# A change to a kernel

A Trainium2 kernel in raw Bass. Each change is traced through the code before it is run; then its result is given, and at the end why.

## The inputs

From the reference program:

~~~python
D_MODEL = 1024
BATCH = 1
SEQ = 512
DEPTH = 2
DEC_BATCH = 8
DEC_SEQ = 4
PAST_LEN = 4096
PAGE_SIZE = 128
N_MIXERS = 2
N_RET_LAYERS = (DEPTH + 1) // 2
N_DN_LAYERS = DEPTH // 2
RET_HEADS = 4
RET_DK = D_MODEL // RET_HEADS
RET_DV = 2 * RET_DK
RET_QW = RET_HEADS * RET_DK
RET_VW = RET_HEADS * RET_DV
RET_IN = 2 * RET_QW + 2 * RET_VW
RET_CHUNK = 128
DN_QK_HEADS = 8
DN_V_HEADS = 16
DN_DK = 128
DN_DV = 128
DN_QW = DN_QK_HEADS * DN_DK
DN_VW = DN_V_HEADS * DN_DV
DN_CONV_CH = 2 * DN_QW + DN_VW
DN_IN = DN_CONV_CH + DN_VW + 2 * DN_V_HEADS
DN_CONV_W = 4
DN_CHUNK = 64
N_EXPERTS = 16
N_GROUPS = 4
EXPERTS_PER_GROUP = N_EXPERTS // N_GROUPS
TOP_K = 2
GROUP_SCORE_K = 2
D_EXPERT = D_MODEL // 4
N_MOD = 6
ALPHA = (2.0 * DEPTH) ** 0.25
BETA_INIT = (8.0 * DEPTH) ** -0.25
LN_EPS = 1e-5
F32 = jnp.float32
kernel_name = "hybrid_retention_gdn_groupmoe_step"
~~~

The reference program's inputs, by name, type and shape:

~~~text
x_prompt: float32 [1, 512, 1024]
x_sample: float32 [8, 4, 1024]
state_ret: float32 [1, 8, 4, 256, 512]
state_dn: float32 [1, 8, 16, 128, 128]
state_conv: float32 [1, 8, 3, 4096]
c_prompt: float32 [1, 1024]
c_sample: float32 [8, 1024]
w_ada: float32 [2, 1024, 6144]
b_ada: float32 [2, 6144]
ln_g: float32 [2, 2, 1024]
ln_b: float32 [2, 2, 1024]
ret_w_in: float32 [1, 1024, 6144]
ret_gn_g: float32 [1, 512]
ret_w_out: float32 [1, 2048, 1024]
dn_w_in: float32 [1, 1024, 6176]
dn_conv_w: float32 [1, 4, 4096]
dn_a_log: float32 [1, 16]
dn_dt_bias: float32 [1, 16]
dn_norm_g: float32 [1, 128]
dn_w_out: float32 [1, 2048, 1024]
router_w: float32 [1024, 16]
router_b: float32 [16]
moe_w_gu: float32 [2, 16, 1024, 512]
moe_w_down: float32 [2, 16, 256, 1024]
~~~

## The kernel

This version passes the check below. Parts that the changes do not touch are left out, as marked.

~~~python
from contextlib import ExitStack
import numpy as np
import concourse.bass as bass
from concourse import mybir
F32 = mybir.dt.float32
I32 = mybir.dt.int32
U32 = mybir.dt.uint32
ALU = mybir.AluOpType
ACT = mybir.ActivationFunctionType
AX = mybir.AxisListType
P = 128
D = 1024
KD = D // P
SEQ, DECB, DECL = 512, 8, 4
NPT = SEQ // P
NS = DECB * DECL
NTOK = SEQ + NS
NT = NPT + 1
NMOD = 6
MODW = NMOD * D
W = 512
HEADS = 4
DK, DV = 256, 512
NE = 16
DE = 256
RING = 3
# ... lines 27 to 29 left out
MAXT = (2 * NTOK) // P + NE
# ... lines 31 to 35 left out
class Chain:
    def __init__(self, eng, sem):
        self.eng, self.sem, self.n = eng, sem, 0
    def mark(self, ins):
        self.n += 1
        ins.then_inc(self.sem, 1)
        return self.n
    def __call__(self, ins):
        self.mark(ins)
        self.eng.wait_ge(self.sem, self.n)
class Core:
# ... lines 47 to 53 stand in the diff
        self.ring = self.sb(ctx, "ring", [P, RING, KD, W])
        self.ps = [ctx.enter_context(nc.psum_tensor(f"bank{i}", [P, W], F32)) for i in range(8)]
# ... lines 56 to 83 stand in the diff
    def __enter__(self):
        return self
    def sem(self, name):
        s = self.core.nc.alloc_semaphore(f"{self.name}_{name}")
        self.sems.append(s)
        return s
    def pool_sem(self, name):
        return self.core.nc.alloc_semaphore(f"{self.name}_{name}")
    def sb(self, name, shape, dt=F32):
        return self.core.sb(self.ctx, f"{self.name}_{name}", shape, dt)
    def __exit__(self, *exc):
        if exc[0] is None:
# ... lines 96 to 103 left out
            self.ctx.close()
        return False
def setup_and_modulation(core):
    nc, d = core.nc, core.dram
# ... lines 108 to 205 stand in the diff
    sp.dma_start(to[0:NS, 1, :], d["mod"][1:1 + DECB, cols].unsqueeze(1).broadcast_to([DECB, DECL, D])
                 ).then_inc(sem, 16)
def sample_parts(pe, core, bank, w):
    for k in range(KD):
        j = k % 4
        last = pe.matmul(bank[NS * j:NS * (j + 1), :], core.hT[:, k, SEQ:NTOK], core.ring[:, w % RING, k, :],
                         start=(k < 4), stop=(k >= 4), skip_group_check=True)
# ... lines 213 to 216 left out
        last = pe.transpose(core.ps[banks[k // 4]][:, (k % 4) * n:(k % 4 + 1) * n],
                            src[0:n, k * P:(k + 1) * P], core.ident[0:n, 0:n])
    return last
def keep_turned(act, core, t, banks, done, dst=None):
    n = rows(t)
    for half in range(2):
        to = core.hT[:, 4 * half:4 * half + 4, tok(t)] if dst is None else dst[:, 4 * half:4 * half + 4, 0:n]
        act.activation(to, core.ps[banks[half]][:, 0:4 * n].rearrange("p (k n) -> p k n", k=4),
                       ACT.Copy).then_inc(done, 1)
def first_features(core):
    nc, d = core.nc, core.dram
    with Stage(core, "in") as st:
        x = st.sb("x", [P, NT, D])
        shift, scale = st.sb("shift", [P, 2, D]), st.sb("scale", [P, 2, D])
        x_in, vec_in, steps, h_done, turned, kept = (st.sem(n) for n in (
# ... lines 232 to 261 left out
def retention(core):
    nc, d = core.nc, core.dram
    ps = core.ps
    H = HEADS
    UNITS = 3 * NT
    with Stage(core, "ret") as st:
# ... lines 268 to 289 left out
        parts = st.sb("parts", [P, W])
# ... lines 291 to 297 left out
        def taken(u):
            h, r = u // UNITS, u % UNITS
            if r < 2 * NT:
                return s["vg_taken"], 2 * NT * h + r + 1
            return s["qk_taken"], NT * h + r - 2 * NT + 1
# ... lines 303 to 317 left out
        with nc.Block() as block:
            @block.sync
            def _(sp):
                for to, name in ((cos, "c_cos"), (sin, "c_sin"), (dec, "c_dec"), (qdec, "c_qdec"), (kdec, "c_kdec"),
                                 (sdec, "c_sdec"), (seqmask, "c_seqmask")):
                    sp.dma_start(to[:], d[name]).then_inc(s["consts"], 16)
                sp.dma_start(dec_s[:], d["c_dec_s"]).then_inc(s["consts"], 16)
                sp.dma_start(kdec_s[:], d["c_kdec_s"]).then_inc(s["consts"], 16)
                sp.dma_start(gn[:], d["ret_gn_g"].broadcast_to([P, DV])).then_inc(s["consts"], 16)
                sp.wait_ge(s["zeroed"], 1)
                for i in range(MINT, MAXT):
                    sp.dma_start(d["y_rows"][P * i:P * (i + 1), :], og[:].rearrange("p a n -> p (a n)")
                                 ).then_inc(s["zeros_out"], 16)
                for i in range(MAXT):
# ... lines 332 to 339 stand in the diff
                        sp.wait_ge(s[f"ss_out{n % 2}"], 16 * (n // 2))
                    sp.dma_start(Ss[:, n % 2], d["state_ret"][0, b, h].rearrange("(a p) v -> p a v", p=P)
                                 ).then_inc(s[f"ss_in{n % 2}"], 16)
                def step(what, h, i):
# ... lines 344 to 350 left out
                    if what == "seq":
# ... lines 352 to 355 left out
                                     ).then_inc(s[f"ss_out{n % 2}"], 16)
# ... lines 357 to 363 stand in the diff
            @block.tensor
            def _(pe):
# ... lines 366 to 372 stand in the diff
                        pe.wait_ge(s["parts_kept"], 3 * h + b + 1)
                        pe.matmul(ps[u % 2][0:NS, :], core.fold[:, :], parts[:, :], start=True, stop=True).then_inc(proj, 1)
# ... lines 375 to 381 stand in the diff
                        last = pe.matmul(ps[u % 2][:, :], core.hT[:, k, tok(t)], core.ring[:, w % RING, k, :],
                                         start=(k == 0), stop=(k == KD - 1))
                    last.then_inc(proj, 1)
                def step(what, h, i):
# ... lines 386 to 470 left out
            def _(act):
                act.wait_ge(s["padded"], 2)
                def project(h, b, t, u):
                    if t == NPT - 1:
                        act.wait_ge(s["parts_done"], 3 * h + b + 1)
                        if u > NT:
                            act.wait_ge(proj, u - NPT + 1)
                        if b == 2 and h > 0:
                            act.wait_ge(s["o_ps"], NT * h)
                        act.activation(parts[:, :], ps[(u + 1) % 2][:, :], ACT.Copy).then_inc(s["parts_kept"], 1)
                    if b == 2:
                        return
                    n = rows(t)
                    act.wait_ge(proj, u + 1)
                    if t == 0 and h >= 2:
                        act.wait_ge(s["gated"], NT * (h - 1))
                        act.wait_ge(s["ss_done"], 2 * DECB * (h - 1))
                    dst = (v, gate)[b]
                    act.activation(dst[0:n, h % 2, t, :], ps[u % 2][0:n, :], (ACT.Copy, ACT.Silu)[b]
                                   ).then_inc(s["vg_taken"], 1)
                def step(what, h, i):
# ... lines 492 to 512 left out
            def _(pool):
# ... lines 514 to 519 left out
                def project(h, b, t, u):
                    if b == 1:
                        pool.wait_ge(*taken(u))
                        n = rows(t)
                        pool.tensor_tensor(gate[0:n, h % 2, t, :], gate[0:n, h % 2, t, :], gn[0:n, :],
                                           ALU.mult).then_inc(s["gate_done"], 1)
                def step(what, h, i):
# ... lines 527 to 547 left out
                program(project, step)
            @block.vector
            def _(dve):
# ... lines 551 to 556 stand in the diff
                    x = NT * h + t
                    dve.wait_ge(proj, u + 1)
                    src = ps[u % 2][0:n, :].rearrange("p (g f) -> p g f", f=P)
                    bc = lambda tab: tab[0:n, t, :].unsqueeze(1).broadcast_to([n, 4, P])
                    if h > 0:
                        dve.wait_ge(s["qkT_turned"], x - NT + 1)
                        if t < NPT:
                            dve.wait_ge(s["kd_done"], NPT * (h - 1) + t + 1)
                        else:
                            dve.wait_ge(s["kds_done"], DECB * h)
                    chain.mark(dve.tensor_tensor(turned[0:n], src, bc(cos), ALU.mult))
                    A = turned[0:n].rearrange("p (s e) f -> p s e f", e=2)
                    X = src.rearrange("p (s e) f -> p s e f", e=2)
                    out = qk[0:n, t, :].rearrange("p (s e f) -> p s e f", e=2, f=P)
                    sines = sin[0:n, t, :].unsqueeze(1).broadcast_to([n, 2, P])
                    chain.mark(dve.tensor_tensor(out[:, :, 1, :], X[:, :, 0, :], sines, ALU.mult))
                    dve.tensor_tensor(out[:, :, 0, :], X[:, :, 1, :], sines, ALU.mult).then_inc(s["qk_taken"], 1)
                    dve.wait_ge(*taken(u))
                    dve.wait_ge(s["dsteps"], chain.n)
                    chain.mark(dve.tensor_tensor(out[:, :, 0, :], A[:, :, 0, :], out[:, :, 0, :], ALU.subtract))
                    dve.tensor_tensor(out[:, :, 1, :], A[:, :, 1, :], out[:, :, 1, :], ALU.add).then_inc(s["rot"], 1)
                    dve.wait_ge(s["rot"], x + 1)
                    dve.wait_ge(s["dsteps"], chain.n)
                def step(what, h, i):
# ... lines 581 to 636 left out
                    if what == "norm":
# ... lines 638 to 642 left out
                        if x == 0:
                            dve.wait_ge(s["zeros_out"], 16 * (2 * MAXT - MINT))
# ... lines 645 to 655 left out
        self.g, self.G, self.beta = f("g", NT, 16), f("G", NT, 16), f("beta", NT, 16)
# ... lines 657 to 660 left out
def delta_gates(core, t, masks):
    nc, d, ps = core.nc, core.dram, core.ps
    with Stage(core, "gates") as st:
        wab, ab = st.sb("wab", [P, KD, 32]), st.sb("ab", [P, NT, 32])
# ... lines 665 to 670 stand in the diff
        s = {n: st.sem(n) for n in ("ins", "conv_in", "zeroed", "ab_done", "ab_kept", "x_done", "absd", "exped", "lned", "aled",
                                    "beta_done", "steps", "g_done", "sums_done", "dif_done", "out_done", "rows_done",
                                    "rows_kept", "rows_out", "smp_ps", "smp_kept", "conv_ps", "conv_kept")}
        with nc.Block() as block:
            @block.sync
            def _(sp):
                sp.dma_start(wab[:], d["dn_w_in"][0, :, 6144:6176].rearrange("(k p) n -> p k n", p=P)).then_inc(s["ins"], 16)
# ... lines 678 to 683 stand in the diff
                sp.dma_start(rows28[4:28, :], d["state_conv"][0].rearrange("b r c -> (b r) c")).then_inc(s["conv_in"], 16)
                sp.wait_ge(s["rows_kept"], 2)
                sp.dma_start(d["G_rows"][0:NPT].rearrange("t h n -> h t n"),
# ... lines 687 to 693 stand in the diff
                for i in range(NT):
# ... lines 695 to 707 left out
                                     start=True, stop=True)
# ... lines 709 to 718 stand in the diff
                last.then_inc(s["rows_done"], 1)
# ... lines 720 to 729 left out
            def _(act):
                act.wait_ge(s["ab_done"], 1)
                act.wait_ge(s["zeroed"], 1)
                act.activation(ab[:, 0:NPT, :], ps[0][:, 0:NPT * 32].rearrange("p (t n) -> p t n", n=32), ACT.Copy
                               ).then_inc(s["ab_kept"], 1)
                act.activation(ab[0:NS, NPT, :], ps[0][0:NS, NPT * 32:NT * 32], ACT.Copy).then_inc(s["ab_kept"], 1)
# ... lines 736 to 739 left out
                act.wait_ge(s["ins"], total)
                act.activation(al[:], al[:], ACT.Exp).then_inc(s["aled"], 1)
                act.wait_ge(s["exped"], 1)
                act.activation(e[:], e[:], ACT.Ln, bias=1.0).then_inc(s["lned"], 1)
                act.activation(t.beta[:], ab[:, :, 16:32], ACT.Sigmoid).then_inc(s["beta_done"], 1)
                act.wait_ge(s["conv_ps"], 1)
                for i in range(2):
                    act.activation(t.conv[:, 16 * i:16 * i + 16, :], ps[4 + i][:, 0:448].rearrange("p (c n) -> p c n", n=28),
                                   ACT.Copy).then_inc(s["conv_kept"], 1)
# ... lines 749 to 786 left out
def delta(core, t, masks):
    nc, d, ps = core.nc, core.dram, core.ps
    G = HEADS
    UN = 21
    HALF = NTOK // 2
    PRE = 3 + SEQ + DECB * 7
    NC = NPT
    with Stage(core, "dn") as st:
# ... lines 795 to 802 left out
        T, TT, X = (st.sb(n, [P, 8, NS]) for n in ("T", "TT", "X"))
# ... lines 804 to 871 left out
        def taken(U):
            g, b, c, half = unit(U)
# ... lines 874 to 879 stand in the diff
        def follow(project, step, later=None, late=LATE):
            for item in schedule():
                if item[0] == "mm":
                    if item[2] == KD - 1:
                        project(item[1])
                    if later and item[2] == late and item[1] > 0:
                        later(item[1] - 1)
                else:
                    step(item[0], item[1], item[2] if len(item) > 2 else None)
        with nc.Block() as block:
            @block.sync
            def _(sp):
                sp.dma_start(ng[:], d["dn_norm_g"].broadcast_to([P, P])).then_inc(s["ins"], 16)
                for h in range(4):
                    src = d["G_rows"][NPT].rearrange("(g h) n -> h g n", h=4)[h, :, 0:NS]
                    sp.dma_start(GBs[quad(h)], src.unsqueeze(0).broadcast_to([NS, G, NS])).then_inc(s["gbs_in"], 16)
# ... lines 896 to 902 left out
                def decay_in(x):
                    g, i = x // NC, x % NC
                    sp.dma_start(GB[:, x % 2], d["G_rows"][i:i + 1, 4 * g:4 * g + 4, :].broadcast_to([P, 4, P])
                                 ).then_inc(s[f"gb_in{x % 2}"], 16)
# ... lines 907 to 913 stand in the diff
                        sp.wait_ge(s["d_done"], x + 1)
# ... lines 915 to 931 left out
                        sp.dma_start(oTd[:, 4 * x:4 * x + 4, ROW], oTs[:]).then_inc(s["oTs_out"], 16)
# ... lines 933 to 942 stand in the diff
                sp.wait_ge(s["oTs_out"], 16 * G)
                sp.wait_ge(s["S_out"], 16 * G)
                for j in range(8):
                    sp.wait_ge(s["cv_kept"], j + 1)
                    cols = slice(W * j, W * (j + 1))
                    sp.dma_start(d["conv_p"][0, 0, :, cols], cv[j % 2][0:3, :]).then_inc(s[f"cv_out{j % 2}"], 16)
# ... lines 949 to 953 left out
            def _(pe):
# ... lines 955 to 965 stand in the diff
                                for h in range(4):
                                    mm = pe.matmul(ps[U % 2][quad(h), 0:P], core.hT[:, kk, ROW],
                                                   core.ring[:, w % RING, kk, h * P:(h + 1) * P],
# ... lines 969 to 1196 left out
                def project(U):
                    g, b, c, half = unit(U)
                    act.wait_ge(core.proj_done[1], U + 1)
                    if b == 2:
                        if c < NC:
                            if g:
                                act.wait_ge(s["og_done"], 4 * (NC * (g - 1) + c + 1))
                            act.activation(z[:, c, :], ps[U % 2][:, :], ACT.Silu).then_inc(s["z_taken"], 1)
                        else:
                            if g:
                                act.wait_ge(s["osg_done"], g)
                            act.activation(zs[:, :], ps[U % 2][:, 0:P], ACT.Silu).then_inc(s["z_taken"], 1)
                        return
                    F, r = fc(g, b, c), fc(g, b, c) % 2
                    seqs = pre[:, r, 3 + SEQ:PRE].rearrange("p (b w) -> p b w", w=7)
                    if half == 0:
                        if F >= 2:
                            act.wait_ge(s["conv_done"], F - 1)
                            act.wait_ge(s["cst_done"], F - 1)
                        act.activation(seqs[:, :, 0:3], t.conv[:, channel(g, b, c), 4:28].rearrange("p (b w) -> p b w", w=3),
                                       ACT.Copy).then_inc(s["pre_parts"], 1)
                        act.activation(pre[:, r, 3:3 + HALF], ps[U % 2][:, 0:HALF], ACT.Copy).then_inc(s["pre_parts"], 1)
                        return
                    act.activation(pre[:, r, 3 + HALF:3 + SEQ], ps[U % 2][:, 0:SEQ - HALF], ACT.Copy).then_inc(s["pre_parts"], 1)
                    act.activation(seqs[:, :, 3:7], ps[U % 2][:, SEQ - HALF:HALF].rearrange("p (b w) -> p b w", w=DECL),
                                   ACT.Copy).then_inc(s["pre_parts"], 1)
# ... lines 1223 to 1347 left out
                def project(U):
                    g, b, c, half = unit(U)
                    if b == 2:
                        pool.wait_ge(s["z_taken"], NT * g + c + 1)
                        if c < NC:
                            zz = z[:, c, :].rearrange("p (h f) -> p h f", h=4)
                            pool.tensor_tensor(zz, zz, ng[:, :].unsqueeze(1).broadcast_to([P, 4, P]), ALU.mult
                                               ).then_inc(s["zg_done"], 1)
                        else:
                            pool.tensor_tensor(zs[:, :], zs[:, :], ng[:, :], ALU.mult).then_inc(s["zg_done"], 1)
                    elif half == 1:
                        F, ch = fc(g, b, c), channel(g, b, c)
                        pool.wait_ge(s["conv_done"], F + 1)
                        pool.tensor_copy(t.conv[:, ch, 0:3], pre[:, F % 2, SEQ:SEQ + 3])
                        pool.tensor_copy(t.conv[:, ch, 3:27].rearrange("p (b w) -> p b w", w=3),
                                         pre[:, F % 2, 3 + SEQ:PRE].rearrange("p (b w) -> p b w", w=7)[:, :, 4:7]
                                         ).then_inc(s["cst_done"], 1)
# ... lines 1365 to 1419 left out
            def _(dve):
# ... lines 1421 to 1526 left out
                def solve_step(what, p, l):
# ... lines 1528 to 1555 left out
                    if what == "P" and l == 4:
# ... lines 1557 to 1559 left out
                        for q in range(4):
                            ins = dve.tensor_tensor(TTf[quad(q), b, :, quad(q)], TT[quad(q)], f8(6, quad(q)), ALU.subtract)
# ... lines 1562 to 1642 left out
                def step(what, x, l):
# ... lines 1644 to 1657 stand in the diff
        t16, both, dest, w = f("t16", NT, NE), f("both", NT, NE), f("dest", NT, NE), f("w", 2, NT)
        cmp5, nt, start, t256 = f("cmp5", NE, NT), f("nt", NE), f("start", NE), f("t256", NE, NE)
        end, exp_t, exp_f = f("end", NE), f("exp_t", MAXT, NE), f("exp_f", MAXT + 1)
# ... lines 1661 to 1691 stand in the diff
                dve.tensor_tensor(e[:], logits[:], bc(mx[:], NE), ALU.subtract).then_inc(shifted, 1)
# ... lines 1693 to 1720 left out
                dve.tensor_tensor(both[:], both[:], bc(rowmask[:], NE), ALU.mult).then_inc(both_done, 1)
# ... lines 1722 to 1743 left out
                chain(dve.tensor_scalar(exp_f[:, 0:MAXT], exp_f[:, 0:MAXT], float(NE - 1), None, ALU.min))
                chain(dve.tensor_scalar(exp_t[:, 0:MAXT // 2, 0:1], tiles[:].rearrange("p (a b) -> p a b", b=2)[:, :, 0:1],
                                        end[:, NE - 1:NE], None, ALU.is_lt))
# ... lines 1747 to 1752 stand in the diff
                for t in range(NT):
# ... lines 1754 to 1758 left out
def experts(core, l, plan):
    nc, d, ps = core.nc, core.dram, core.ps
# ... lines 1761 to 1764 left out
    with Stage(core, f"exp{l}") as st:
# ... lines 1766 to 1770 left out
        s = {n: st.sem(n) for n in names}
# ... lines 1772 to 1776 left out
        def tiles(eng, step, first=0):
# ... lines 1778 to 1784 left out
        with nc.Block() as block:
            @block.sync
            def _(sp):
                def step(i, v, p, early):
# ... lines 1789 to 1856 left out
            def _(act):
# ... lines 1858 to 1863 left out
                def step(i, v, p, early):
# ... lines 1865 to 1885 left out
            def _(dve):
                def step(i, v, p, early):
# ... lines 1888 to 1899 left out
            def _(pool):
                pool.sem_inc(s["y_free"], 2)
                last = pool.value_load(plan.experts[0:1, MAXT:MAXT + 1], min_val=1, max_val=MAXT // 2 - 1)
                with pool.Fori(0, last + 1) as p:
                    for v in range(2):
                        pool.wait_ge(s["y_kept_act"], p * 2 + (v + 2))
                        pool.wait_ge(s["y_kept_dve"], p * 2 + (v + 2))
                        pool.dma_start(yr[:, bass.ds(p * 2 + v, 1), :], y[:, v, :]).then_inc(s[f"y_out{v}"], 16)
                        pool.wait_ge(s[f"y_out{v}"], p * 16 + 16)
                        pool.sem_inc(s["y_free"], 1)
def combine(core, l, plan, x_from, x_to, more):
    nc, d, ps = core.nc, core.dram, core.ps
    SLOTS = 3 if more else NT
    with Stage(core, f"comb{l}") as st:
# ... lines 1914 to 1916 left out
        s = {n: st.sem(n) for n in ("steps", "y_used", "weighed", "turned", "kept")}
        for t in range(NT):
            s[f"got{t}"] = st.pool_sem(f"outputs_got{t}")
        with nc.Block() as block:
            @block.sync
            def _(sp):
                r.gates(sp)
                r.load(sp, x_from)
# ... lines 1925 to 1931 stand in the diff
            @block.gpsimd
# ... lines 1933 to 1998 left out
class Residual:
    def __init__(self, core, st, l, half, more):
        self.core, self.l, self.half, self.more = core, l, half, more
# ... lines 2002 to 2017 left out
        for to, name in ((self.g, "ln_g"), (self.b, "ln_b")):
# ... lines 2019 to 2025 left out
    def load(self, sp, source):
        for t in range(NT):
            sp.dma_start(self.x[0:rows(t), t, :], source(t)).then_inc(self.x_in[t], 16)
# ... lines 2029 to 2049 left out
    def fold_vectors(self, dve, chain, spare):
        dve.wait_ge(self.vec_in, self.vec_total)
        for m, n in ((0, P), (1, NS)):
            scale, shift, fold = self.scale[0:n, m, :], self.shift[0:n, m, :], spare[0:n, :]
# ... lines 2054 to 2056 left out
    def join(self, dve, chain, t, pieces, y_taken):
# ... lines 2058 to 2064 left out
        for cols, y, scratch in pieces:
            ins = dve.scalar_tensor_tensor(scratch, self.gate[0:n, m, cols], 1.0, y, ALU.add, ALU.mult)
            if y_taken is None:
                chain(ins)
            else:
                ins.then_inc(y_taken[0], 1)
# ... lines 2071 to 2089 left out
def mixer_end(core, l, oT, x_from, x_to, hk, logits):
    nc, d, ps = core.nc, core.dram, core.ps
    with Stage(core, f"end{l}") as st:
        extra = st.sb("extra", [P, KD, W])
        scratch = st.sb("scratch", [P, 2, W])
        parts = st.sb("parts", [P, 2, W])
        rw = st.sb("rw", [P, KD, NE])
# ... lines 2097 to 2103 stand in the diff
            def _(sp):
# ... lines 2105 to 2113 left out
            def _(pe):
                for j in range(3):
                    pe.wait_ge(*core.arrival(base + j))
# ... lines 2117 to 2158 left out
            def _(dve):
                chain = Chain(dve, s["steps"])
                chain(dve.memset(logits[:], 0.0))
                taken = [s["y_taken"], 0]
# ... lines 2163 to 2192 left out
def constants():
# ... lines 2194 to 2212 left out
    ds = s[None, :] - s[:, None]
    same = (s[None, :] // DECL == s[:, None] // DECL)
# ... lines 2215 to 2227 left out
    c["c_before"] = np.tile((e[None, :] < e[:, None])[None], (P, 1, 1)).astype(f)
    c["c_tiles"] = np.tile(np.arange(MAXT, dtype=f), (P, 1))
    c["c_rowmask"] = np.ones((P, NT), f)
    c["c_rowmask"][NS:, NPT] = 0
    c["c_own"] = own.astype(f)
    c["c_incl"] = (i[:, None] <= i[None, :]).astype(f)
# ... lines 2234 to 2239 stand in the diff
    c["c_own4"] = np.tile(own.astype(f), (4, 1))
# ... lines 2241 to 2244 left out
_NAMES = ["x_prompt", "x_sample", "state_ret", "state_dn", "state_conv", "c_prompt", "c_sample", "w_ada", "b_ada",
          "ln_g", "ln_b", "ret_w_in", "ret_gn_g", "ret_w_out", "dn_w_in", "dn_conv_w", "dn_a_log", "dn_dt_bias",
          "dn_norm_g", "dn_w_out", "router_w", "router_b", "moe_w_gu", "moe_w_down"]
# ... lines 2248 to 2254 stand in the diff
        x = nc.dram_tensor(name + "_rows", [NTOK, D], F32).ap()
        d[name] = lambda t, x=x: x[tok(t), :]
    d["rows"] = nc.dram_tensor("expert_rows", [MAXT * P, D], F32).ap()
# ... lines 2258 to 2274 left out
    with ExitStack() as ctx:
        core = Core(nc, ctx, d)
        core.out_block = lambda l, j: wo[l][:, 8 * (j // 2):8 * (j // 2) + 8, W * (j % 2):W * (j % 2) + W]
# ... lines 2278 to 2283 left out
        with ExitStack() as mid:
            tables = Gates(core, mid)
            masks = {"incl": core.sb(mid, "incl", [P, P]), "incl_s": core.sb(mid, "incl_s", [NS, NS]),
                     "same": core.sb(mid, "same", [NS, NS]), "levels": core.sb(mid, "levels", [P, 5, NS]),
# ... lines 2288 to 2321 left out
def kernel(**inputs):
# ... lines 2323 to 2330 left out
    for name, value in given.items():
        a = _np.ascontiguousarray(value)
        arrays[f"in_{name}_dram"] = a
        args.append(nc.dram_tensor(f"in_{name}_dram", a.shape, _mybir.dt.from_np(a.dtype), kind="ExternalInput").ap())
    outs = []
    for i, (shape, dtype) in enumerate(_OUTS):
        dt = _mybir.dt.from_np(_np.dtype(dtype))
        outs.append(nc.dram_tensor(f"out_{i}_dram", shape, dt, kind="ExternalOutput").ap())
# ... lines 2339 to 2341 left out
~~~

## The check

Each version is built for the chip and then run in the instruction-level simulator with its race detector on. The run must end, and the outputs must be finite and agree with the reference within bounds. A version can fail by a data race, a semaphore race, a deadlock, NaN or inf, wrong values, a read of memory that it has not written, or a refusal by the build. The simulator fills memory that was never written with NaN and refuses most reads of bytes that still belong to an earlier tile.

## Change 1, to the kernel above

~~~diff
--- before.py
+++ after.py
@@ -47,7 +47,6 @@
     def __init__(self, nc, ctx, dram):
         self.nc, self.ctx, self.dram = nc, ctx, dram
         self.ident = self.sb(ctx, "ident", [P, P])
-        self.ones = self.sb(ctx, "ones", [P, P])
         self.fold = self.sb(ctx, "fold", [P, NS])
         self.eps = self.sb(ctx, "eps", [P, 4])
         self.hT = self.sb(ctx, "hT", [P, KD, NTOK])
@@ -56,28 +55,69 @@
         self.landed = [ctx.enter_context(nc.semaphore(f"weights_landed{s}")) for s in range(RING)]
         self.ada_done = ctx.enter_context(nc.semaphore("ada_done"))
         self.proj_done = [ctx.enter_context(nc.semaphore(f"proj_done{l}")) for l in range(2)]
-        self.blocks = [((self.ada_done, w + 1), 1) for w in range(2 * MODW // W)]
-        self.base = [None, None]
+        self.ada_bias, self.ada_kept, self.ada_out = (ctx.enter_context(nc.semaphore(n)) for n in ("ada_bias", "ada_kept", "ada_out"))
+        self.cT = self.sb(ctx, "cT", [P, KD, NS])
+        self.res = self.sb(ctx, "res", [P, P])
+        self.blocks, self.ada_w, self.mix, self.ada_at = [], [], [[], []], [{}, {}]
+        self.loaded = 0
+        def modulation(n):
+            l, cols = n // (MODW // W), slice(W * (n % (MODW // W)), W * (n % (MODW // W)) + W)
+            src = dram["w_ada"][l].rearrange("(k p) n -> p k n", p=P)[:, :, cols]
+            self.ada_w.append(len(self.blocks))
+            self.blocks.append(((self.ada_done, n + 1), [(slice(0, KD), slice(0, W), src)]))
+        for n in range(4):
+            modulation(n)
         for l in range(2):
-            self.base[l] = len(self.blocks)
             for j, pieces in enumerate(dram["mixer_blocks"][l]):
                 n = NT * (j + 1) if l == 0 else 21 * (j // 3) + (8, 16, 21)[j % 3]
+                self.mix[l].append(len(self.blocks))
                 self.blocks.append(((self.proj_done[l], n) if j < 12 else None, pieces))
-        self.next = [b for b in self.base]
+                if 2 - l <= j < 10 - l:
+                    self.ada_at[l][j] = len(self.ada_w)
+                    modulation(len(self.ada_w))
+            if l == 0:
+                for n in range(4):
+                    modulation(len(self.ada_w))
     def sb(self, ctx, name, shape, dt=F32):
         return ctx.enter_context(self.nc.sbuf_tensor(name, shape, dt))
     def arrival(self, w):
-        n = sum(x if isinstance(x, int) else len(x) for _, x in self.blocks[w % RING:w + 1:RING])
+        n = sum(len(pieces) for _, pieces in self.blocks[w % RING:w + 1:RING])
         return self.landed[w % RING], 16 * n
-    def mixer_weights(self, sp, l, count=1):
-        for _ in range(count):
-            w = self.next[l]
-            free = self.blocks[w - RING][0]
+    def load(self, sp, last):
+        while self.loaded <= last:
+            w = self.loaded
+            free = self.blocks[w - RING][0] if w >= RING else None
             if free:
                 sp.wait_ge(*free)
             for chunks, cols, src in self.blocks[w][1]:
                 sp.dma_start(self.ring[:, w % RING, chunks, cols], src).then_inc(self.landed[w % RING], 16)
-            self.next[l] += 1
+            self.loaded += 1
+    def bias_in(self, sp, n, to=None):
+        l, col = n // (MODW // W), W * (n % (MODW // W))
+        if to is None:
+            sp.wait_ge(self.ada_out, 16 * n)
+            to = self.res[:]
+        src = self.dram["b_ada"][l, col:col + W].rearrange("(j o c) -> j o c", j=4, o=1).broadcast_to([4, NS, P])
+        sp.dma_start(to, src).then_inc(self.ada_bias, 16)
+    def modulation_out(self, sp, n, src=None):
+        l, col = n // (MODW // W), W * (n % (MODW // W))
+        sp.wait_ge(self.ada_kept, n + 1)
+        src = self.res[:] if src is None else src
+        to = self.dram["mod"][:, l * MODW + col:l * MODW + col + W].rearrange("r (j c) -> j r c", j=4)
+        sp.dma_start(to, src).then_inc(self.ada_out, 16)
+    def modulate(self, pe, n, bank):
+        w = self.ada_w[n]
+        pe.wait_ge(*self.arrival(w))
+        for k in range(KD):
+            for j in range(4):
+                last = pe.matmul(bank[NS * j:NS * (j + 1), 0:P], self.cT[:, k, :], self.ring[:, w % RING, k, P * j:P * (j + 1)],
+                                 start=(k == 0), stop=(k == KD - 1), skip_group_check=True)
+        last.then_inc(self.ada_done, 1)
+    def keep_modulation(self, dve, n, bank, to=None):
+        to = self.res[:] if to is None else to
+        dve.wait_ge(self.ada_done, n + 1)
+        dve.wait_ge(self.ada_bias, 16 * (n + 1))
+        dve.tensor_tensor(to, bank[:, 0:P], to, ALU.add).then_inc(self.ada_kept, 1)
 class Stage:
     def __init__(self, core, name):
         self.core, self.name, self.sems, self.ctx = core, name, [], ExitStack()
@@ -108,98 +148,52 @@
     with Stage(core, "ada") as st:
         NC = 1 + DECB
         c_rows = st.sb("c_rows", [NC, D])
-        cT = st.sb("cT", [P, KD, 32])
-        parts = st.sb("parts", [P, RING, W])
-        fold = st.sb("fold", [P, NC])
-        mod = st.sb("mod", [NC, 2 * MODW])
-        consts_in, c_in, bias_in = st.sem("consts_in"), st.sem("c_in"), st.sem("bias_in")
+        cT = core.cT
+        res = st.sb("res", [P, 4, P])
+        consts_in, c_in = st.sem("consts_in"), st.sem("c_in")
         zeroed, c_silu, c_turned, cT_ready = st.sem("zeroed"), st.sem("c_silu"), st.sem("c_turned"), st.sem("cT_ready")
-        parts_kept, folded, block_kept = st.sem("parts_kept"), st.sem("folded"), st.sem("block_kept")
-        mod_out = st.sem("mod_out")
-        NB = 2 * MODW // W
-        w_ada = [d["w_ada"][l].rearrange("(k p) n -> p k n", p=P) for l in range(2)]
         with nc.Block() as block:
             @block.sync
             def _(sp):
+                sp.dma_start(c_rows[0:1, :], d["c_prompt"]).then_inc(c_in, 16)
+                sp.dma_start(c_rows[1:NC, :], d["c_sample"]).then_inc(c_in, 16)
                 sp.dma_start(core.ident[:, :], d["c_ident"]).then_inc(consts_in, 16)
-                sp.dma_start(fold[:, :], d["c_fold"]).then_inc(consts_in, 16)
+                core.load(sp, RING - 1)
                 sp.dma_start(core.eps[:, :], d["c_eps"]).then_inc(consts_in, 16)
                 sp.dma_start(core.fold[:, :], d["c_fold4"]).then_inc(consts_in, 16)
-                sp.dma_start(c_rows[0:1, :], d["c_prompt"]).then_inc(c_in, 16)
-                sp.dma_start(c_rows[1:NC, :], d["c_sample"]).then_inc(c_in, 16)
-                for l in range(2):
-                    sp.dma_start(mod[:, l * MODW:(l + 1) * MODW],
-                                 d["b_ada"][l:l + 1, :].broadcast_to([NC, MODW])).then_inc(bias_in, 16)
-                for s in range(RING):
-                    sp.dma_start(core.ring[:, s], w_ada[0][:, :, s * W:(s + 1) * W]).then_inc(core.landed[s], 16)
-                per = MODW // W // RING
-                for l in range(2):
-                    with sp.Fori(1 - l, per) as i:
-                        for s in range(RING):
-                            sp.wait_ge(core.ada_done, i * RING + (l * per * RING + s - RING + 1))
-                            sp.dma_start(core.ring[:, s], w_ada[l][:, :, bass.ds((i * RING + s) * W, W)]
-                                         ).then_inc(core.landed[s], 16)
-                core.mixer_weights(sp, 0, RING)
-                for l in range(2):
-                    sp.wait_ge(block_kept, NB // 2 * (l + 1) + RING)
-                    sp.dma_start(d["mod"][:, l * MODW:(l + 1) * MODW],
-                                 mod[:, l * MODW:(l + 1) * MODW]).then_inc(mod_out, 16)
-                sp.wait_ge(mod_out, 32)
-                sp.wait_ge(consts_in, 64)
+                for n in range(4):
+                    core.bias_in(sp, n, res[:, n, :])
+                core.load(sp, core.mix[0][2])
+                for n in range(4):
+                    core.modulation_out(sp, n, res[:, n, :])
+                sp.wait_ge(core.ada_out, 16 * 4)
+                sp.wait_ge(consts_in, 48)
             @block.gpsimd
             def _(pool):
-                pool.memset(core.ones[:, :], 1.0).then_inc(zeroed, 1)
                 pool.memset(cT[:, :, :], 0.0).then_inc(zeroed, 1)
             @block.scalar
             def _(act):
                 act.wait_ge(c_in, 32)
                 act.activation(c_rows[:, :], c_rows[:, :], ACT.Silu).then_inc(c_silu, 1)
-                act.wait_ge(zeroed, 2)
+                act.wait_ge(zeroed, 1)
                 act.wait_ge(c_turned, 1)
                 act.activation(cT[:, :, 0:NC], core.ps[7][:, 0:KD * NC].rearrange("p (k m) -> p k m", k=KD),
                                ACT.Copy).then_inc(cT_ready, 1)
-                with act.Fori(0, NB // RING) as i:
-                    for s in range(RING):
-                        act.wait_ge(core.ada_done, i * RING + (s + 1))
-                        act.activation(parts[:, s, :], core.ps[s][:, :], ACT.Copy).then_inc(parts_kept, 1)
             @block.tensor
             def _(pe):
-                pe.wait_ge(consts_in, 64)
+                pe.wait_ge(consts_in, 48)
                 pe.wait_ge(c_silu, 1)
                 for k in range(KD):
                     last = pe.transpose(core.ps[7][:, k * NC:(k + 1) * NC], c_rows[:, k * P:(k + 1) * P],
                                         core.ident[0:NC, 0:NC])
                 last.then_inc(c_turned, 1)
                 pe.wait_ge(cT_ready, 1)
-                def products(i, s):
-                    pe.wait_ge(core.landed[s], i * 16 + 16)
-                    for k in range(KD):
-                        j = k % 4
-                        last = pe.matmul(core.ps[s][32 * j:32 * j + 32, :], cT[:, k, :], core.ring[:, s, k, :],
-                                         start=(k < 4), stop=(k >= 4), skip_group_check=True)
-                    last.then_inc(core.ada_done, 1)
-                def fold_up(i, s):
-                    pe.wait_ge(parts_kept, i * RING + (s + 1))
-                    pe.wait_ge(block_kept, i * RING + RING)
-                    pe.matmul(core.ps[RING + s][0:NC, :], fold[:, :], parts[:, s, :],
-                              start=True, stop=True).then_inc(folded, 1)
-                with pe.Fori(0, NB // RING) as i:
-                    products(i, 0)
-                    products(i, 1)
-                    fold_up(i, 0)
-                    products(i, 2)
-                    fold_up(i, 1)
-                    fold_up(i, 2)
+                for n in range(4):
+                    core.modulate(pe, n, core.ps[n])
             @block.vector
             def _(dve):
-                dve.sem_inc(block_kept, RING)
-                dve.wait_ge(bias_in, 32)
-                with dve.Fori(0, NB // RING) as i:
-                    for s in range(RING):
-                        dve.wait_ge(folded, i * RING + (s + 1))
-                        cols = bass.ds((i * RING + s) * W, W)
-                        dve.tensor_tensor(mod[:, cols], core.ps[RING + s][0:NC, :], mod[:, cols],
-                                          ALU.add).then_inc(block_kept, 1)
+                for n in range(4):
+                    core.keep_modulation(dve, n, core.ps[n], res[:, n, :])
 def vectors_in(sp, d, l, part, to, sem):
     cols = slice(l * MODW + part * D, l * MODW + (part + 1) * D)
     sp.dma_start(to[:, 0, :], d["mod"][0:1, cols].broadcast_to([P, D])).then_inc(sem, 16)
@@ -332,8 +326,13 @@
                     sp.dma_start(d["rows"][P * i:P * (i + 1), :], og[:].rearrange("p a n -> p (a n)")
                                  ).then_inc(s["zeros_out"], 16)
                 def project(h, b, t, u):
-                    if t == 0 and (h, b) != (0, 0):
-                        core.mixer_weights(sp, 0)
+                    j = 3 * h + b
+                    if t == 0 and j:
+                        core.load(sp, core.mix[0][j] + RING - 1)
+                    if j in core.ada_at[0] and t == 0:
+                        core.bias_in(sp, core.ada_at[0][j])
+                    if j in core.ada_at[0] and t == NPT:
+                        core.modulation_out(sp, core.ada_at[0][j])
                 def state_in(h, b):
                     n = DECB * h + b
                     if n >= 2:
@@ -357,7 +356,8 @@
                         if n + 2 < DECB * H:
                             state_in((n + 2) // DECB, (n + 2) % DECB)
                 program(project, step)
-                core.mixer_weights(sp, 0)
+                core.load(sp, core.mix[0][14])
+                sp.wait_ge(core.ada_out, 16 * 12)
                 sp.wait_ge(s["s_out"], 16 * H)
                 for k in range(2):
                     sp.wait_ge(s[f"ss_out{k}"], 16 * H * DECB // 2)
@@ -366,7 +366,8 @@
                 pe.wait_ge(s["consts"], 160)
                 pe.wait_ge(s["padded"], 2)
                 def project(h, b, t, u):
-                    w = core.base[0] + 3 * h + b
+                    w = core.mix[0][3 * h + b]
+                    n = core.ada_at[0].get(3 * h + b)
                     if t == 0:
                         pe.wait_ge(*core.arrival(w))
                     if t == NPT:
@@ -375,7 +376,12 @@
                         return
                     if u >= 2:
                         pe.wait_ge(*taken(u - 2))
+                    if n is not None and t == NPT - 1:
+                        pe.wait_ge(core.ada_kept, n + 1)
                     for k in range(KD):
+                        if n is not None and t == NPT - 2 and k == KD // 2:
+                            pe.wait_ge(*taken(u - 1))
+                            core.modulate(pe, n, ps[(u + 1) % 2])
                         if t == NPT - 1 and k == KD // 2:
                             pe.wait_ge(*taken(u - 1))
                             sample_parts(pe, core, ps[(u + 1) % 2], w).then_inc(s["parts_done"], 1)
@@ -551,6 +557,8 @@
                 chain = Chain(dve, s["dsteps"])
                 dve.wait_ge(s["consts"], 160)
                 def project(h, b, t, u):
+                    if t == NPT - 2 and 3 * h + b in core.ada_at[0]:
+                        core.keep_modulation(dve, core.ada_at[0][3 * h + b], ps[(u + 1) % 2])
                     if b != 2:
                         return
                     n = rows(t)
@@ -665,6 +673,7 @@
         dt, al, rowmask = st.sb("dt", [P, 16]), st.sb("al", [P, 16]), st.sb("rowmask", [P, NT])
         x, e = st.sb("x", [P, NT, 16]), st.sb("e", [P, NT, 16])
         gseq = st.sb("gseq", [NS, DECB, 16])
+        ones = st.sb("ones", [P, P])
         gT = st.sb("gT", [16, NTOK])
         tri, tri_s, same = masks["incl"], masks["incl_s"], masks["same"]
         rows28 = st.sb("rows28", [28, 4096])
@@ -678,6 +687,7 @@
                 sp.dma_start(dt[:], d["dn_dt_bias"].broadcast_to([P, 16])).then_inc(s["ins"], 16)
                 sp.dma_start(al[:], d["dn_a_log"].broadcast_to([P, 16])).then_inc(s["ins"], 16)
                 sp.dma_start(rowmask[:], d["c_rowmask"]).then_inc(s["ins"], 16)
+                sp.dma_start(ones[:], d["c_ones"]).then_inc(s["ins"], 16)
                 for name, to in masks.items():
                     sp.dma_start(to[:], d["c_" + name]).then_inc(s["ins"], 16)
                 sp.dma_start(rows28[0:4, :], d["dn_conv_w"][0]).then_inc(s["conv_in"], 16)
@@ -687,7 +697,7 @@
                              gT[:, 0:SEQ].rearrange("h (t n) -> h t n", n=P)).then_inc(s["rows_out"], 16)
                 sp.dma_start(d["G_rows"][NPT, :, 0:NS], gT[:, SEQ:NTOK]).then_inc(s["rows_out"], 16)
                 sp.wait_ge(s["rows_out"], 32)
-            total = 16 * (4 + len(masks))
+            total = 16 * (5 + len(masks))
             @block.tensor
             def _(pe):
                 pe.wait_ge(s["ins"], total)
@@ -709,10 +719,10 @@
                 last.then_inc(s["sums_done"], 1)
                 for i in range(NT):
                     n = rows(i)
-                    last = pe.matmul(ps[2][0:n, i * 16:(i + 1) * 16], core.ones[:, :] if i < NPT else same[:, :], t.g[0:n, i, :],
+                    last = pe.matmul(ps[2][0:n, i * 16:(i + 1) * 16], ones[:, :] if i < NPT else same[:, :], t.g[0:n, i, :],
                                      start=True, stop=True)
                 last.then_inc(s["sums_done"], 1)
-                pe.matmul(ps[3][:, 0:P], core.ones[0:NS, :], gseq[:].rearrange("p b h -> p (b h)"),
+                pe.matmul(ps[3][:, 0:P], ones[0:NS, :], gseq[:].rearrange("p b h -> p (b h)"),
                           start=True, stop=True).then_inc(s["sums_done"], 1)
                 for i in range(NPT):
                     last = pe.matmul(ps[6][0:16, i * P:(i + 1) * P], t.g[:, i, :], tri[:, :], start=True, stop=True)
@@ -874,6 +884,7 @@
             if b == 2:
                 return s["z_taken"], NT * g + c + 1
             return s["pre_parts"], 4 * fc(g, b, c) + 2 + 2 * half
+        ada = {UN * (j // 3) + (0, 8, 16)[j % 3] + 3: n for j, n in core.ada_at[1].items()}
         LATE = 3
         ROW = slice(SEQ, NTOK)
         quad = lambda q: slice(NS * q, NS * (q + 1))
@@ -907,7 +918,7 @@
                 decay_in(0)
                 decay_in(1)
                 state_in(0)
-                first = {UN * g + u: j for g in range(G) for j, u in enumerate((0, 8, 16))}
+                first = {UN * g + u: 3 * g + j for g in range(G) for j, u in enumerate((0, 8, 16))}
                 def step(what, x, h):
                     g, i = x // NC, x % NC
                     if what == "AD" and x + 2 < NC * G:
@@ -933,10 +944,15 @@
                 for item in schedule():
                     if item[0] == "mm":
                         if item[2] == 0 and item[1] in first and item[1] > 0:
-                            core.mixer_weights(sp, 1)
+                            core.load(sp, core.mix[1][first[item[1]]] + RING - 1)
+                        if item[2] == 0 and item[1] + 3 in ada:
+                            core.bias_in(sp, ada[item[1] + 3])
+                        if item[2] == 0 and item[1] - 1 in ada:
+                            core.modulation_out(sp, ada[item[1] - 1])
                     else:
                         step(item[0], item[1], item[2] if len(item) > 2 else None)
-                core.mixer_weights(sp, 1)
+                core.load(sp, core.mix[1][14])
+                sp.wait_ge(core.ada_out, 16 * 24)
                 for k in range(2):
                     sp.wait_ge(s[f"ss_out{k}"], 16 * 8)
                 sp.wait_ge(s["oT_out"], 16 * NC * G)
@@ -955,11 +971,16 @@
                 ident = core.ident
                 def product(U, k):
                     g, b, c, half = unit(U)
-                    w = core.base[1] + 3 * g + b
+                    w = core.mix[1][3 * g + b]
                     if k == 0:
                         pe.wait_ge(*core.arrival(w))
                         if U >= 2:
                             pe.wait_ge(*taken(U - 2))
+                        if U - 1 in ada:
+                            pe.wait_ge(core.ada_kept, ada[U - 1] + 1)
+                    if U in ada and k == KD // 2:
+                        pe.wait_ge(*taken(U - 1))
+                        core.modulate(pe, ada[U], ps[(U + 1) % 2])
                     if b == 2 and c == NPT:
                         if k == KD - 1:
                             for kk in range(KD):
@@ -1644,14 +1665,17 @@
                     chunk_step(what, x)
                     solve_step(what, x, l)
                     sample_step(what, x, l)
-                follow(lambda U: None, step, convolve)
+                def project(U):
+                    if U in ada:
+                        core.keep_modulation(dve, ada[U], ps[(U + 1) % 2])
+                follow(project, step, convolve)
 def routing(core, l, hk, logits, plan):
     nc, d, ps = core.nc, core.dram, core.ps
     with Stage(core, f"route{l}") as st:
         f = lambda name, *shape: st.sb(name, [P, *shape])
-        strict, bias, cw4, cw16, thr, before, tiles, rowmask = (
+        strict, bias, cw4, cw16, thr, before, tiles, rowmask, ones = (
             f("strict", P), f("bias", NE), f("cw4", 4), f("cw16", NE), f("thr", NT), f("before", NE, NE),
-            f("tiles", MAXT), f("rowmask", NT))
+            f("tiles", MAXT), f("rowmask", NT), f("ones", P))
         mx, e, probs, sel = f("mx", NT), f("e", NT, NE), f("probs", NT, NE), f("sel", NT, NE)
         pairs, gs, geq = f("pairs", NT * 4, 6), f("gs", NT, 4), f("geq", NT, 4)
         one = [f("one0", NT, NE), f("one1", NT, NE)]
@@ -1661,31 +1685,46 @@
         consts, steps, shifted, exped, both_done, rank_done, placed = (
             st.sem(n) for n in ("consts", "steps", "shifted", "exped", "both_done", "rank_done", "placed"))
         sent = st.pool_sem("rows_sent")
+        late = range(12, 16)
+        res = st.sb("res", [P, 4, P]) if l == 0 else None
         with nc.Block() as block:
             @block.sync
             def _(sp):
                 for to, name in ((strict, "c_strict"), (cw4, "c_cw4"), (cw16, "c_cw16"), (thr, "c_thr"),
-                                 (before, "c_before"), (tiles, "c_tiles"), (rowmask, "c_rowmask")):
+                                 (before, "c_before"), (tiles, "c_tiles"), (rowmask, "c_rowmask"), (ones, "c_ones")):
                     sp.dma_start(to[:], d[name]).then_inc(consts, 16)
                 sp.dma_start(bias[:], d["router_b"].rearrange("(o e) -> o e", o=1).broadcast_to([P, NE])
                              ).then_inc(consts, 16)
+                if l == 0:
+                    core.load(sp, core.ada_w[late[0]] + RING - 1)
+                    for n in late:
+                        core.bias_in(sp, n, res[:, n - late[0], :])
+                    core.load(sp, core.ada_w[late[-1]])
+                    for n in late:
+                        core.modulation_out(sp, n, res[:, n - late[0], :])
+                    sp.wait_ge(core.ada_out, 16 * (late[-1] + 1))
             @block.scalar
             def _(act):
                 act.wait_ge(shifted, 1)
                 act.activation(e[:], e[:], ACT.Exp).then_inc(exped, 1)
             @block.tensor
             def _(pe):
+                if l == 0:
+                    for n in late[:3]:
+                        core.modulate(pe, n, ps[n - late[0] + 1])
                 pe.wait_ge(both_done, 1)
                 for t in range(NT + 1):
                     out = ps[0][:, t * NE:(t + 1) * NE]
                     for u in range(min(t + 1, NT)):
-                        last = pe.matmul(out, strict[:, :] if u == t else core.ones[:, :], both[:, u, :],
+                        last = pe.matmul(out, strict[:, :] if u == t else ones[:, :], both[:, u, :],
                                          start=(u == 0), stop=(u == min(t, NT - 1)))
                 last.then_inc(rank_done, 1)
+                if l == 0:
+                    core.modulate(pe, late[3], ps[4])
             @block.vector
             def _(dve):
                 chain = Chain(dve, steps)
-                dve.wait_ge(consts, 16 * 8)
+                dve.wait_ge(consts, 16 * 9)
                 bc = lambda a, n: a.unsqueeze(2).broadcast_to([P, a.shape[1], n])
                 row = lambda a, n: a.unsqueeze(1).broadcast_to([P, n, a.shape[1]])
                 chain(dve.tensor_reduce(mx[:], logits[:], AX.X, ALU.max))
@@ -1747,6 +1786,9 @@
                 chain(dve.tensor_reduce(exp_f[:, MAXT:MAXT + 1], exp_t[:, 1:MAXT // 2, 0:1].rearrange("p a b -> p (a b)"),
                                         AX.X, ALU.add))
                 chain(dve.tensor_copy(plan.experts[:], exp_f[0:1, :]))
+                if l == 0:
+                    for n in late:
+                        core.keep_modulation(dve, n, ps[n - late[0] + 1], res[:, n - late[0], :])
             @block.gpsimd
             def _(pool):
                 pool.wait_ge(placed, 1)
@@ -1925,7 +1967,7 @@
                 r.vectors(sp)
                 if more:
                     sp.wait_ge(s[f"got{NT - 1}"], 32)
-                    core.mixer_weights(sp, l + 1, RING)
+                    core.load(sp, core.mix[l + 1][0] + RING - 1)
                 for t in range(NT):
                     r.store(sp, t, x_to)
                 r.stored(sp)
@@ -2097,7 +2139,7 @@
         r = Residual(core, st, l, 0, True)
         names = ("parts_done", "parts_kept", "extra_in", "rw_in", "y_done", "y_taken", "steps", "turned", "kept", "logits_done", "logits_kept")
         s = {n: st.sem(n) for n in names}
-        base = core.base[l] + 12
+        base = core.mix[l][12]
         blocks = [core.ring[:, (base + j) % RING] for j in range(3)] + [extra[:]]
         with nc.Block() as block:
             @block.sync
@@ -2234,6 +2276,7 @@
     c["c_incl_s"] = ((s[:, None] <= s[None, :]) & same).astype(f)
     c["c_same"] = same.astype(f)
     r = np.arange(NS)
+    c["c_ones"] = np.ones((P, P), f)
     c["c_ident4"] = np.tile(np.eye(NS, dtype=f), (4, 1))
     c["c_incl4"] = np.tile(c["c_incl_s"], (4, 1))
     c["c_lower4"] = np.tile(((r[None, :] < r[:, None]) & same).astype(f), (4, 1))
@@ -2248,7 +2291,7 @@
 def build(nc, names, args, outs):
     d = dict(zip(names, args))
     (d["y_p"], d["y_s"], d["ret_p"], d["ret_s"], d["dn_p"], d["dn_s"], d["conv_p"], d["conv_s"]) = outs
-    d["mod"] = nc.dram_tensor("mod_rows", [1 + DECB, 2 * MODW], F32).ap()
+    d["mod"] = nc.dram_tensor("mod_rows", [NS, 2 * MODW], F32).ap()
     d["oT"] = nc.dram_tensor("oT_spill", [P, 16, NTOK], F32).ap()
     d["G_rows"] = nc.dram_tensor("G_rows", [NT, 16, P], F32).ap()
     for name in ("x1", "x2", "x3"):
~~~

### Trace

1. Hunks in order.
- Core: `ones` goes; `cT` [P,8,32], `res` [P,P], and semaphores `ada_bias`, `ada_kept`, `ada_out` come. The block list now mixes modulation and mixer blocks. New helpers: `load`, `bias_in`, `modulation_out`, `modulate`, `keep_modulation`.
- "ada" stage: four blocks n=0..3, banks 0..3, stage-local `res` [P,4,P].
- retention: sp, pe and dve carry n=4..11 through banks 0/1.
- gates: local `ones`, `total` rises by one DMA.
- delta: `ada` map, n=16..23, banks 0/1.
- routing: local `ones`, consts 9 DMAs, n=12..15 in banks 1..4 when l is 0.
- combine and mixer_end: new ring indices.
- constants `c_ones`; `d["mod"]` grows to 32 rows.

2. Block list. n=0..3 sit at w=0..3. Then `mix[0]` = 4,5,6, n=4 at w=7, j=3 at w=8, and so on. `2 - l <= j < 10 - l` gives j=2..9 for l=0 (n=4..11) and j=1..8 for l=1 (n=16..23); n=12..15 lie between. The total is 24 = 2*6144/512. Features need parts 0,1 of layer 0 (n=0..3), the retention end waits for 12 outputs, routing 0 yields n=12..15 (layer 1 parts 0,1) before combine 0, and delta yields the rest. The order of uses holds.

3. Can `load` stall? In "ada", `load(sp, 2)` has w<RING. `load(sp, core.mix[0][2])` loads 3..6, waiting for `ada_done` 1..4; in `modulate` PE waits only for arrivals, so it advances. In retention at j=2, `load` to 8 waits for block 5, freed by `proj_done` 10, reached after j=1. At j=3, w=8..10: block 7 is n=4, done at t=2 of j=2. The last, `mix[0][14]`, waits for j=11. Layer 0's blocks with `free` None (j=12..14) are overwritten only in routing, after the mixer_end stage. No cycle.

4. `arrival(w)` sums pieces with the same residue. A slot's next load is issued only after its previous block is used, so no intermediate count is shared. Blocks now carry piece lists throughout, so `len(pieces)` is right.

5. Is `cT` complete? `pool.memset(cT...)` covers all 32 columns and Act waits for `zeroed` 1 before overwriting columns 0..8. PE waits for `cT_ready`. Nothing is left unwritten; columns 9..31 are zero, so mod rows 9..31 are bias only and unread.

6. `modulate`: K=128, M=32, N=128, outputs at partitions 0, 32, 64, 96 of one bank. The four groups have `start=(k == 0)`. The Trainium skill's PSUM page makes the zero region bank by quadrant, so each start clears only its own group. Operands are legal: SBUF inputs, one PSUM bank out, fp32.

7. `keep_modulation` adds PSUM and SBUF on DVE: one PSUM tensor input, legal. DMA shapes [4,32,128] against [128,128] hold equal element order; partition p=32j+r matches the matmul's layout. The existing [32,D] against [8,4,D] copy has the same split.

8. Retention banks, h=0, b=2: u=12 at t=2. PE fills ps[0] to k=3, waits for `taken(11)`, and modulates into ps[1]. At u=13, t=3, it waits for `ada_kept` n+1 before writing ps[1]. DVE keeps at t=2 before taking u=12. Its earlier qk takes precede in program order. At t=3, the parts go to ps[0] after `taken(12)`. No collision. The last, j=9: u=47, same parity argument.

9. `res` reuse there: `bias_in(n)` waits for `ada_out` 16n. For n=4 that is 64, every increment so far. Each later n has one output outstanding, so the count is complete. `ada_bias` likewise has only one DMA in flight, since the next bias waits for the previous output. This region is ordered.

10. Delta: `ada` has U=11,19,24,... PE modulates at k=4 into ps[(U+1)%2] after `taken(U - 1)`; U+1 waits for `ada_kept`. U=19 is c=3 of z; U=20 writes its z sample into ps[0] only after the keep. DVE keeps at k=7 of U. `bias_in(16)` waits for 256, all 16 outputs. Closed by `pe.wait_ge(core.ada_kept, ada[U - 1] + 1)`.

11. Gates: 5 DMAs plus masks, matching `total`. Routing consts: 8 names plus bias = 9, matching `16 * 9`. Every `core.ones` reader shown has a local `ones`. In routing, PE modulates three, does ranks in ps[0], then the fourth; load of n=15 waits for `ada_done` 13, reached before. No stall.

12. The "ada" biases. SP issues, with no wait between:
`for n in range(4): core.bias_in(sp, n, res[:, n, :])`. With `to` given, the `ada_out` wait is skipped, so four DMAs are in flight on the one semaphore `ada_bias`. DVE runs `dve.wait_ge(self.ada_bias, 16 * (n + 1))`: 16, 32, 48, 64. Can 16 be met without DMA 0 having landed? Each DMA contributes up to 16 separate increments. The DMA page says completion is not FIFO per issuing engine and that two DMAs in flight sharing one semaphore let a later one's increments fill the earlier count. Here, for instance, 12 increments of DMA 0 and 4 of DMA 1 make 16.

13. Does something else order them? DVE also waits for `ada_done` n+1, but that comes from PE, which waits only for `core.arrival(w)`, `consts_in` and `cT_ready`. For n=0..2 none covers the bias DMAs: weight blocks 0..2 are issued earlier, and block 3 is issued after the biases. So DVE may read and overwrite `res[:, 0, :]` while DMA 0 still writes it. Only n=3, with count 64, is complete. The fault is in the wait: different increments can meet it.

14. Routing repeats it: `core.bias_in(sp, n, res[:, n - late[0], :])` for 12..15, waits of 208, 224, 240, 256 with four in flight. Compare outputs: `ada_out` 64 and 256 are full totals and sound. Elsewhere in the printed code, parallel loads either have their own semaphore (`x_in[t]`, `got{t}`, `gb_in{x % 2}`) or are awaited in full (`consts` 160, the old `bias_in` 32). The intermediate count is new.

15. Space: persistent SBUF changes by +1024+512-512 = +1024 bytes, and the left-out stages prevent a total; growth is small.

16. Ranking: the structure, banks, ring and values hold. The fault met first is the intermediate wait on `ada_bias` in the first stage, present in the ordering on every schedule even if bytes usually land in time. It is also a possible data race on `res`, but its root is a semaphore value that different DMAs can reach. The forecast is a semaphore race, with some doubt whether the checker treats same-queue DMAs as ordered.

Verdict before the run: it fails with a semaphore race (chance of passing: 24 in 100).

### Result

The version failed with a semaphore race.

~~~text
SemaphoreRace: DVE (I-242) waits for semaphore $106 ada_bias >= 16, which can be met by SP (I-60) (incremented it to 16) and also by SP (I-63) (incremented it to 64): on hardware the wait may pass after either.
~~~

## Trying a fix

Step 12 found this fault: DVE's wait `ada_bias >= 16` counts among four open SP bias DMAs, I-60 reaching 16 and I-63 reaching 64. Step 14 names the routing copy. Each batch must wait for its full total, 64 or 256; the shared helper mends both.

~~~diff
--- before.py
+++ after.py
@@ -115,7 +115,8 @@
         last.then_inc(self.ada_done, 1)
     def keep_modulation(self, dve, n, bank, to=None):
+        biases = n + 1 if to is None else 4 * (n // 4 + 1)
         to = self.res[:] if to is None else to
         dve.wait_ge(self.ada_done, n + 1)
-        dve.wait_ge(self.ada_bias, 16 * (n + 1))
+        dve.wait_ge(self.ada_bias, 16 * biases)
         dve.tensor_tensor(to, bank[:, 0:P], to, ALU.add).then_inc(self.ada_kept, 1)
 class Stage:
~~~

Batches 0..3 and 12..15 now wait for 64 and 256, totals that need every DMA issued so far. The single loads keep `n + 1`, each issued after the previous output landed. SP issues all four biases without waiting for DVE, so the larger counts add no cycle. No space is added. What remains is a second fault in stages that the first stop hid, above all in retention, delta or the left-out lines. Chance of passing: 77 in 100.

The patched version passed the check.

The pass confirms that waiting for the full totals removes the reported race; a chip was not tried. The patch cures the fault: DVE adds a batch's biases only once all four have landed. With it, n=0..2 and n=12..14 also wait for later biases; one semaphore for each load would avoid that. The one helper covers both batches, so the routing wait was not tested alone. The run met no second fault in the stages that the first stop had hidden.

## Why change 1 failed

The deciding rule is the message's and also the DMA page's, in the Trainium skill: completion is not FIFO per issuing engine, so DMAs that share a semaphore can fill an earlier one's count. Where a wait counts such DMAs' increments, one that it does not count is safe only if it is ordered after that wait or after the increments that it counted; the later biases here are neither.

The kernel before the change put both bias DMAs on `bias_in` and waited for the full 32. A chip that ran change 1 would be exposed to the early pass and to a stale or mixed bias; no chip run shows it.

The trace in hindsight. The trace's forecast was right, and by the real cause: steps 12 and 13 decided it. The failing run stopped before showing the second site, in step 14; the patched version waits for 256 there. Step 13 leaves out PE's wait for `c_silu`, which does not cover the bias DMAs either. The result settles the doubt in step 16: the checker does not take the order in which SP issued these DMAs as an order of their increments. The patched version keeps the ring, bank and `ada` map logic of steps 3, 8 and 10, and its run met no fault there. Step 4 rested on the left-out contents of `mixer_blocks`, and step 15 could form no SBUF total.

To carry over. When several DMAs can be in flight on one semaphore, as when a helper gains a path that skips its wait, check each intermediate count awaited on it. An increment that the wait does not count must be ordered after that wait or after the increments that it counted; where the DMAs have no such order, of the counts awaited on that semaphore only the total of them all proves that any one has landed.
